# A change to a kernel

A Trainium2 kernel in raw Bass. Each change is traced through the code before it is run; then its result is given, and at the end why.

## The inputs

From the reference program:

~~~python
D_MODEL = 1024
BATCH = 1
SEQ = 256
DEPTH = 2
DEC_BATCH = 8
DEC_SEQ = 16
PAST_LEN = 256
CHUNK = 64
N_HEADS = 16
HEAD_DIM = D_MODEL // N_HEADS
D_FF = 2816
CONV_K = 31
N_A = DEPTH // 2
N_B = DEPTH - N_A
N_SUB = 3
ALPHA = float((2 * DEPTH) ** 0.25)
BETA = float((8 * DEPTH) ** -0.25)
Q_BLOCK = 128
LN_EPS = 1e-5
kernel_name = 'yoco_conformer_fox_stream_step'
_drawn_inputs = setup_inputs
def setup_inputs(seed: int = 0) -> dict:
    key = jax.random.key(seed)
    ks = jax.random.split(key, 40)
    n = lambda i, shape, s: jax.random.normal(ks[i], shape, jnp.float32) * s
    D = D_MODEL
    return {
        'x_prompt': n(0, (BATCH, SEQ, D), 1.0),
        'x_sample': n(1, (DEC_BATCH, DEC_SEQ, D), 1.0),
        'cache_conv': n(2, (N_A, DEC_BATCH, CONV_K - 1, D), 0.5),
        'cache_k': n(3, (DEC_BATCH, PAST_LEN, N_HEADS, HEAD_DIM), 1.0),
        'cache_v': n(4, (DEC_BATCH, PAST_LEN, N_HEADS, HEAD_DIM), BETA),
        'cache_logf': jax.nn.log_sigmoid(3.0 + n(5, (DEC_BATCH, PAST_LEN, N_HEADS), 1.0)),
        'c_prompt': n(6, (BATCH, D), 1.0),
        'c_sample': n(7, (DEC_BATCH, D), 1.0),
        'w_ada': n(8, (DEPTH, D, N_SUB * 3 * D), 0.1 * D ** -0.5),
        'b_ada': n(9, (DEPTH, N_SUB * 3 * D), 0.01),
        'ln_g': 1.0 + n(10, (DEPTH, N_SUB, D), 0.01),
        'ln_b': n(11, (DEPTH, N_SUB, D), 0.01),
        'ffn_w_gate': n(12, (DEPTH, 2, D, D_FF), D ** -0.5),
        'ffn_w_up': n(13, (DEPTH, 2, D, D_FF), D ** -0.5),
        'ffn_w_down': n(14, (DEPTH, 2, D_FF, D), BETA * D_FF ** -0.5),
        'pw1_w': n(15, (N_A, D, 2 * D), D ** -0.5),
        'pw1_b': n(16, (N_A, 2 * D), 0.01),
        'dw_w': n(17, (N_A, CONV_K, D), CONV_K ** -0.5),
        'dw_b': n(18, (N_A, D), 0.01),
        'conv_ln_g': 1.0 + n(19, (N_A, D), 0.01),
        'conv_ln_b': n(20, (N_A, D), 0.01),
        'pw2_w': n(21, (N_A, D, D), BETA * D ** -0.5),
        'pw2_b': n(22, (N_A, D), 0.01),
        'w_ada_kv': n(23, (D, 2 * D), 0.1 * D ** -0.5),
        'b_ada_kv': n(24, (2 * D,), 0.01),
        'w_k': n(25, (D, D), D ** -0.5),
        'w_v': n(26, (D, D), BETA * D ** -0.5),
        'w_f': n(27, (D, N_HEADS), D ** -0.5),
        'b_f': jnp.linspace(1.0, 6.0, N_HEADS, dtype=jnp.float32) + n(28, (N_HEADS,), 0.01),
        'w_q': n(29, (N_B, D, D), D ** -0.5),
        'w_o': n(30, (N_B, D, D), BETA * D ** -0.5),
    }
def setup_inputs(seed=0):
    import zlib
    import numpy as np
    out = dict(_drawn_inputs(seed))
    spreads = {}
    factors = {'cache_logf': 8.0,
     'b_ada': 3.721,
     'pw1_b': 5.351,
     'dw_b': 8.0,
     'conv_ln_g': 8.0,
     'conv_ln_b': 8.0,
     'pw2_b': 7.823,
     'b_ada_kv': 3.964}
    for name, (base, spread) in spreads.items():
        noise = np.random.default_rng([zlib.crc32(name.encode()), seed]).standard_normal(out[name].shape)
        drawn = base * np.exp(spread * noise) if base else spread * noise
        out[name] = __import__('jax').numpy.asarray(drawn.astype(out[name].dtype))
    for name, factor in factors.items():
        out[name] = (out[name] * factor).astype(out[name].dtype)
    return out
~~~

## The kernel

This version passes the check below. Parts that the changes do not touch are left out, as marked.

~~~python
from contextlib import ExitStack
import numpy as np
import concourse.bass as bass
from concourse import mybir
F32 = mybir.dt.float32
F32R = mybir.dt.float32r
ALU = mybir.AluOpType
ACT = mybir.ActivationFunctionType
AX = mybir.AxisListType
P = 128
D = 1024
KT = D // P
SEQ = 256
DB, DS = 8, 16
T = SEQ + DB * DS
FF = 2816
FT = FF // P
PAST = 256
H, HD = 16, 64
CK = 31
HIST = CK - 1
QUADS = (CK + 3) // 4
UROW = HIST + SEQ + DB * (HIST + DS)
UW = UROW + 2
UR = UROW - 2
NG = 1 + DB
# ... lines 27 to 29 left out
RING = 4
NB32 = T // 32
DOWN_K = ((0, 8), (8, 7), (15, 7))
FFN_UNITS = 2 * FT + 3 * KT
# ... lines 34 to 37 left out
U_PW2 = U_PW1 + 2 * KT
# ... lines 39 to 42 left out
U_Q = U_FFN2 + FFN_UNITS
U_O = U_Q + KT
# ... lines 45 to 64 left out
N_PAR = PAR["_end"][1]
PARTS = ((0, 1), (1, 1), (2, 2), (4, 2), (6, 2))
C_ID, C_ONES, C_SELH, C_MP, C_MS, C_HEAD = 0, 128, 256, 512, 640, 656
N_CONST = 664
# ... lines 69 to 83 stand in the diff
    for s, places in enumerate(PLACES):
        for kq, place in enumerate(places):
            before = seen.setdefault(place, [])
            uses.append((len(before), before[-1] if before else None))
            before.append(4 * s + kq)
    return uses
PIECE_USES = _piece_uses()
def build_program(nc, W, ADA0, ADA, par_d, con_d, x_d, c_d, conv_d, cw_d, kt_d, v_d, lf_d, wf_d,
                  y_o, kT_o, v_o, lf_o, conv_o, nc_d):
    with ExitStack() as ctx:
        place = [(nc.sbuf_base + 31) // 32 * 32]
        def at(name, shape, offset, dt=F32):
            return nc.alloc_sbuf_tensor_at(name, shape, dt, offset=offset)
# ... lines 97 to 101 left out
        def sem(name):
            return ctx.enter_context(nc.semaphore(name))
        xa = sb("xa", [P, KT, T])
        z = sb("z", [P, KT, T])
        hH = sb("hH", [P, KT, T], F32R)
        hL = sb("hL", [P, KT, T], F32R)
# ... lines 108 to 110 left out
        araw = sb("araw", [P, 2, 2, 512])
        hid = place[0]
        hidH = sb("hidH", [P, FT, T], F32R)
        hidL = sb("hidL", [P, FT, T], F32R)
        BLK = KT * T * 4
# ... lines 116 to 119 left out
        o4 = hid + 4 * KT * UW + 8 * QUADS * P
# ... lines 121 to 130 left out
        hH_off = hH.manual_sbuf_range[0]
        lfA = at("lfA", [H, NCUM], hH_off)
# ... lines 133 to 137 left out
        lf_l = at("lf_l", [H, T], hL_off)
        lf_m = at("lf_m", [H, T], hL_off + 4 * T)
        lf_e = at("lf_e", [H, T], hL_off + 8 * T)
        lf_g = at("lf_g", [H, T], hL_off + 12 * T)
        lf_n = at("lf_n", [H, T], hL_off + 16 * T)
        q32 = at("q32", [P, KT, T], hid)
# ... lines 144 to 153 stand in the diff
        par = sb("par", [P, N_PAR])
        con = sb("con", [P, C_SELH])
        conR = sb("conR", [P, N_ROUND], F32R)
        mods = sb("mods", [P, KT * N_VEC, NG])
# ... lines 158 to 165 left out
        sg = sb("sg", [P, 2, T])
        tmp = sb("tmp", [P, 2, T])
        epS = sb("epS", [P, 2, DB * DS])
        zs = sb("zs", [P, T])
        rstd = sb("rstd", [P, T])
        mS = sb("mS", [P, T])
# ... lines 172 to 174 left out
        sqs = sb("sqs", [P, T])
        eps = sb("eps", [P, 1])
        adaT = sb("adaT", [P, 4, 32])
        qbd = sb("qbd", [P, 2, KT, 2 * DS])
        nmx = sb("nmx", [P, 4, 2])
        rsm = sb("rsm", [P, 4, 2])
        rin = sb("rin", [P, 4, 2])
        mT = at("mT", [P, NB32, 32], zs.manual_sbuf_range[0])
# ... lines 183 to 190 stand in the diff
        sg_off = sg.manual_sbuf_range[0]
        prS = [at("prS0", [P, NK], sg_off), at("prS1", [P, 512], sg_off + 4 * NK), at("prS2", [P, NK], hid + 65536),
# ... lines 193 to 198 stand in the diff
        MEAN, VAR, ADB = bank[6], bank[4], bank[7]
        def pcol(name, c=0, n=1):
            a = PAR[name][0]
            return par[:, bass.ds(a + c, n)]
        par_in, wf_in, con_in, x_in, c_in, convc_in, lf_in, conv_out = (sem(n) for n in (
            "par_in", "wf_in", "con_in", "x_in", "c_in", "convc_in", "lf_in", "conv_out"))
        land_in = [sem(f"land_in{i}") for i in range(FIRST_CHUNKS)]
        w_in = [sem(f"w_in{i}") for i in range(RING)]
# ... lines 207 to 213 stand in the diff
        z_ready = sem("z_ready")
        c_mm, cs_done, xc_done, xcp_done, y0_done = (sem(n) for n in (
            "c_mm", "cs_done", "xc_done", "xcp_done", "y0_done"))
        sq_done, sqs_done, ys_done, mean_ok, var_ok = (sem(n) for n in (
            "sq_done", "sqs_done", "ys_done", "mean_ok", "var_ok"))
        ms_done, sd_done = sem("ms_done"), sem("sd_done")
        vr_done, rs_done, zc_done, zn_done = (sem(n) for n in (
            "vr_done", "rs_done", "zc_done", "zn_done"))
        mt_done, vt_done, m2_done, rc_done = (sem(n) for n in ("mt_done", "vt_done", "m2_done", "rc_done"))
        ab0_done, ab_done, hp_done, hs1_done, hs_done, hh_done, hl_done, xa_done = (sem(n) for n in (
            "ab0_done", "ab_done", "hp_done", "hs1_done", "hs_done", "hh_done", "hl_done", "xa_done"))
        sm_done = sem("sm_done")
        gm_done = sem("gm_done")
        ep1_done = sem("ep1_done")
        sg_done = [sem(f"sg_done{i}") for i in range(4)]
        prod = [sem(f"prod{i}") for i in range(4)]
        hidh = [sem(f"hidh{i}") for i in range(4)]
        hidl = [sem(f"hidl{i}") for i in range(4)]
        hist_ok, sig_done, u_done, cv_mm, convst_ok = (sem(n) for n in (
            "hist_ok", "sig_done", "u_done", "cv_mm", "convst_ok"))
        taps_in = [sem(f"taps_in{i}") for i in range(2)]
        u4_in = [sem(f"u4_in{i}") for i in range(3)]
        silu_done = sem("silu_done")
# ... lines 237 to 245 stand in the diff
        s_mm, nm_done, p_done, ri_done, pn_done, t_mm, pt_done, pv_mm, pv_free = (sem(n) for n in (
            "s_mm", "nm_done", "p_done", "ri_done", "pn_done", "t_mm", "pt_done", "pv_mm", "pv_free"))
        y_done = sem("y_done")
        GATE_VEC = [V_L0 + 2, V_L0 + 5, V_L0 + 8, V_L1 + 2, V_L1 + 5, V_L1 + 8]
        MODS = [(-1, 0, V_L0, False), (0, 1, V_L0 + 3, False), (2, 2, V_L0 + 6, False),
                (3, 3, V_KV, True), (3, 3, V_L1, False), (4, 4, V_L1 + 3, False), (5, 5, V_L1 + 6, False)]
        M_S0, M_S1, M_PW2, M_S2, M_KV, M_S3, M_S4, M_O, M_S5 = range(9)
        FFN_M = [M_S0, M_S2, M_S3, M_S5]
# ... lines 254 to 276 stand in the diff
        def last_in(places, s):
            return eaten(max(4 * b + kq for b in s for kq in range(4) if PLACES[b][kq][0] in places))
        def shifted_rows(queue, d, t):
# ... lines 280 to 282 left out
        block = ctx.enter_context(nc.Block())
        @block.sync
        def _(sp):
# ... lines 286 to 289 left out
            def w_units(n, count, wait=True):
                for j in range(count):
                    w_unit(n + j, j % RING, wait)
            def piece(s, kq):
                place, before = PLACES[s][kq], PIECE_USES[4 * s + kq][1]
                if before is not None and place[:3] == "raw":
                    sp.wait_ge(a_mm, eaten(before))
                sp.dma_start(piece_tile(place), ADA[4 * s + kq]).then_inc(piece_in[place], 16)
            def loop_piece(s, kq):
                sp.wait_ge(a_mm, 4 * s + kq + 1)
                sp.dma_start(araw[:, kq % 2], ADA[4 * s + kq]).then_inc(piece_in[RAW4[kq]], 16)
            def ffn(fi):
                u, (s, n_up, n_down) = FFN_U[fi], FFN_ADA[fi]
# ... lines 303 to 314 stand in the diff
                        w_units(u + 2 * RING + RING * i, RING)
                if fi == 3:
                    with sp.Fori(0, 5) as i:
                        w_units(u + 48 + RING * i, RING)
                    return
                gap = FFN_GAP[fi]
# ... lines 321 to 342 left out
            for p, c in enumerate(FIRST):
                for j in range(2):
                    sp.dma_start(land[:, c, j], ADA0[2 * c + j]).then_inc(land_in[c], 16)
                if p == 1:
                    sp.dma_start(z[:], x_d).then_inc(x_in, 16)
                    w_units(U_FFN0, RING, wait=False)
# ... lines 349 to 355 left out
            def conv_tile(d):
                sp.wait_ge(u_done, 2 + d + 1)
                if d > 2:
                    sp.wait_ge(cv_mm, d - 2)
                for t in range(2):
                    shifted_rows(sp, d, t)
                if d > 1:
                    sp.wait_ge(cv_mm, d - 1)
# ... lines 364 to 368 left out
            for i in range(4):
# ... lines 370 to 373 left out
                if i == 2:
                    piece(B_CONV, 2)
                    piece(B_CONV, 3)
# ... lines 377 to 389 stand in the diff
                piece(B_PW2_GAP[1], kq)
            sp.wait_ge(conv_out, 16)
            for kq in range(4):
                piece(B_PW2_GAP[2], kq)
            ffn(1)
            sp.wait_ge(a_mm, last_in("H", FFN_GAP[1]))
# ... lines 396 to 438 stand in the diff
                sp.wait_ge(pv_mm, AT["s", b - 2] + 1)
                stream_v(b)
                new_v(b)
            w_units(U_O + RING, RING)
            piece(B_O_GAP[0], 0)
            piece(B_O_GAP[0], 1)
            sp.wait_ge(pv_free, NJ)
            for s, kq in ((0, 2), (0, 3), (1, 0), (1, 1), (1, 2), (1, 3)):
                piece(B_O_GAP[s], kq)
            ffn(3)
# ... lines 449 to 454 left out
        def _(pool):
            g = nc.gpsimd
            g.memset(qbd[:], 0.0).then_inc(init_pool, 1)
            def center(n, q):
                pool.wait_ge(cs_done, n + 1)
                if q == 2:
                    pool.wait_ge(xa_done, KT * (n + (n == 0)))
                if q == 0:
                    g.tensor_tensor(z[:, 0, :], z[:, 0, :], cS[:], ALU.subtract).then_inc(y0_done, 1)
                else:
                    ks = slice(2 * q, 2 * q + 2)
                    g.tensor_tensor(xa[:, ks, :], xa[:, ks, :], cS[:].unsqueeze(1).to_broadcast([P, 2, T]),
                                    ALU.subtract).then_inc(xcp_done, 1)
            def add_tile(n, k):
                pool.wait_ge(z_ready, 2 + KT * n + k + 1)
                if k == 2:
                    g.tensor_tensor(zs[:], z[:, 1, :], z[:, 2, :], ALU.add).then_inc(ys_done, 1)
                elif k > 2:
                    pool.wait_ge(ys_done, 5 * n + k - 2)
                    g.tensor_tensor(zs[:], zs[:], z[:, k, :], ALU.add).then_inc(ys_done, 1)
            def add_square(n, k):
                pool.wait_ge(sq_done, KT * n + k + 1)
                if k == 1:
                    g.tensor_tensor(sqs[:], sqb[:, 0], sqb[:, 1], ALU.add).then_inc(sqs_done, 1)
                else:
                    pool.wait_ge(sqs_done, 6 * n + k - 1)
                    g.tensor_tensor(sqs[:], sqs[:], sqb[:, k % 2], ALU.add).then_inc(sqs_done, 1)
# ... lines 482 to 487 left out
            def modulate(mi):
# ... lines 489 to 492 left out
                for k0, nk in PARTS:
# ... lines 494 to 500 left out
                    dd = streams(dst[:, ks, SEQ:T])
                    g.tensor_tensor(dd, streams(z[:, ks, SEQ:T]),
                                    over_tokens(Am[:, mi % 2, ks, 1:NG], nk), ALU.mult).then_inc(hs1_done, nk)
# ... lines 504 to 506 left out
            def residual(e):
                for k in range(KT):
                    c = e * KT + k
                    g.tensor_scalar(xa[:, k, :], z[:, k, :], gA[:, c:c + 1], bA[:, c:c + 1],
                                    ALU.mult, ALU.add).then_inc(xa_done, 1)
# ... lines 512 to 518 left out
            g.memset(uF[:, :, UROW:UW], 0.0).then_inc(hist_ok, 1)
# ... lines 520 to 539 left out
            pool.wait_ge(hl_done, 8 * M_KV + 8)
# ... lines 541 to 545 left out
            def block_q(b):
                for hh in range(2):
                    rows = slice(HD * hh, HD * hh + HD)
                    g.tensor_copy(qbd[rows, b % 2, :, DS * hh:DS * hh + DS],
                                  q32[rows, :, SEQ + DS * b:SEQ + DS * b + DS]).then_inc(qbd_done, 1)
                    pool.wait_ge(qbd_done, 2 * b + hh + 1)
            def pair_q(i):
                for hh in range(2):
                    rows = slice(HD * hh, HD * hh + HD)
                    g.tensor_copy(qP[rows, i % 2, hh, :], q32[rows, i, 0:SEQ]).then_inc(qp_done, 1)
                    pool.wait_ge(qp_done, 2 * i + hh + 1)
# ... lines 557 to 574 left out
        def _(act):
            a = nc.scalar
            def refill(n, slot, wait_used=True):
                if wait_used:
                    act.wait_ge(w_used, n - (RING - 1))
                act.wait_ge(w_in[slot], landed(n, slot))
                a.activation(wH[:, slot, :], raw[:, slot, :], ACT.Copy).then_inc(w_hi, 1)
# ... lines 582 to 601 left out
            def split_h(m, mi, src, dst):
                if mi:
                    act.wait_ge(ab_done, mi)
                if mi in (1, 5):
                    act.wait_ge(a_mm, last_in("H", FFN_GAP[mi // 2]))
                for k0, nk in PARTS:
# ... lines 608 to 620 left out
                    a.activation(dst[:, k0:k0 + nk, :], src[:, k0:k0 + nk, :], ACT.Copy).then_inc(hh_done, nk)
                    if mi == 0 and k0 == 1:
                        for n in range(RING):
                            refill(n, n, wait_used=False)
            def ffn(fi):
                u = FFN_U[fi]
                def gate_up(i):
                    for j in range(2):
                        f, n = 2 * i + j, u + 4 * i + 2 * j
                        act.wait_ge(w_used, n + 1)
                        act.wait_ge(prod[fi], f + 1)
                        a.activation(sg[:, j, :], bank[2 * j][:, 0:T], ACT.Silu).then_inc(sg_done[fi], 1)
                        refill(n + RING, 2 * j)
                        refill(n + RING + 1, 2 * j + 1)
                        act.wait_ge(prod[fi], f + 3)
                        a.activation(hidH[:, f, :], tmp[:, j, :], ACT.Copy).then_inc(hidh[fi], 1)
# ... lines 637 to 658 left out
            a.activation(conR[:, P:N_ROUND], conS[:], ACT.Copy).then_inc(conr_done, 1)
# ... lines 660 to 662 left out
            act.wait_ge(hl_done, 8 * M_S1 + 8)
            for d in range(KT):
# ... lines 665 to 674 left out
                if d > 2:
                    act.wait_ge(cv_mm, d - 2)
# ... lines 677 to 685 left out
            act.wait_ge(a_mm, last_in("H", B_CONV_GAP))
            for k0, nk in PARTS:
                act.wait_ge(zn_done, KT * 1 + k0 + nk)
                for k in range(k0, k0 + nk):
                    a.activation(h32[:, k, :], z[:, k, :], ACT.Silu, bias=pcol("cln_b", k),
                                 scale=pcol("cln_g", k)).then_inc(silu_done, 1)
                act.wait_ge(silu_done, k0 + nk)
                a.activation(hH[:, k0:k0 + nk, :], h32[:, k0:k0 + nk, :], ACT.Copy).then_inc(hh_done, nk)
# ... lines 694 to 708 left out
            for i in range(2):
                if i == 1:
                    act.wait_ge(lf_chain, 1)
                    a.activation(lf_e[:], lf_e[:], ACT.Exp, scale=-1.0).then_inc(lfe_done, 1)
                    act.wait_ge(lfe_done, 1)
                    a.activation(lf_g[:], lf_e[:], ACT.Ln, bias=1.0).then_inc(lfg_done, 1)
                for j in range(RING):
                    n = U_K + RING * i + j
# ... lines 717 to 742 stand in the diff
                    b, w = buffer(n, half), width(kind, half)
                    act.wait_ge(nm_done, 2 * n + half + 1)
                    if n >= 2:
                        act.wait_ge(t_mm, 2 * n - 4 + half + 1)
                    for hh in range(2 if kind == "p" else 1):
                        op = a.activation(prS[b][:, hh * w:hh * w + w], bank[b][:, hh * w:hh * w + w], ACT.Exp,
                                          bias=nmx[:, b, hh:hh + 1], accum_out=rsm[:, b, hh:hh + 1])
                    op.then_inc(p_done, 1)
            def evac_t(n):
                kind, _ = JOBS[n]
# ... lines 753 to 771 stand in the diff
                    act.wait_ge(pv_free, NJ)
                a.activation(hH[:, k0:k0 + nk, :], z[:, k0:k0 + nk, :], ACT.Copy).then_inc(hh_done, nk)
            projected(U_O, 5)
            split_h(M_S5, 6, h32, hH)
# ... lines 776 to 783 left out
        def _(dve):
# ... lines 785 to 790 left out
            def refill(n, slot):
                dve.wait_ge(w_hi, n + 1)
                v.tensor_tensor(wL[:, slot, :], raw[:, slot, :], wH[:, slot, :].bitcast(F32), ALU.subtract)\
                    .then_inc(w_lo, 1)
            def modulation(s, bank=ADB):
                dve.wait_ge(a_mm, 4 * s + 6)
# ... lines 797 to 800 left out
                v.tensor_tensor(mods[:, bass.ds(k, 4), :], adaT[:, :, 0:NG],
                                pcol("b_ada", k, 4).unsqueeze(2).to_broadcast([P, 4, NG]), ALU.add).then_inc(a_mod, 1)
            def first_modulation(p):
# ... lines 804 to 810 left out
                v.tensor_tensor(mods[:, k:k + 2, :], adaT[:, 0:2, 0:NG],
                                pcol("b_ada", k, 2).unsqueeze(2).to_broadcast([P, 2, NG]), ALU.add).then_inc(a0_mod, 1)
            def center(n, k0, nk):
                dve.wait_ge(cs_done, n + 1)
                v.tensor_tensor(xa[:, k0:k0 + nk, :], xa[:, k0:k0 + nk, :],
                                cS[:].unsqueeze(1).to_broadcast([P, nk, T]), ALU.subtract).then_inc(xc_done, 1)
            def normalise(n, h=None, gap=(), second=bank[5]):
# ... lines 818 to 822 left out
                def scaled(k0, nk):
                    ks = slice(k0, k0 + nk)
                    dve.wait_ge(zc_done, KT * n + k0 + nk)
                    v.tensor_tensor(z[:, ks, :], z[:, ks, :],
                                    rstd[:].unsqueeze(1).to_broadcast([P, nk, T]), ALU.mult).then_inc(zn_done, nk)
                dve.wait_ge(ms_done, n + 1)
                v.transpose(mT[:].rearrange("p b c -> p (b c)"), mS[:]).then_inc(mt_done, 1)
# ... lines 830 to 835 left out
                v.tensor_tensor(vC[:, 1], vT[:, :, 0], vC[:, 0], ALU.subtract).then_inc(vr_done, 1)
# ... lines 837 to 848 left out
                if h:
                    if gap:
                        dve.wait_ge(a_mm, last_in("HL", gap) if any(PLACES[s][1][0] in "HL" for s in gap) else 2)
# ... lines 852 to 865 left out
            def prepare_first(pair):
# ... lines 867 to 870 left out
                shift, scale = mods[:, 2 * pair:2 * pair + 2, :], mods[:, KT + 2 * pair:KT + 2 * pair + 2, :]
# ... lines 872 to 876 left out
            def prepare(mi):
                _, e, vec, _ = MODS[mi]
                dve.wait_ge(a_mod, 1 + 2 * (vec + 2) - FIRST_CHUNKS // 2)
                shift, scale = mods[:, KT * vec:KT * vec + KT, :], mods[:, KT * vec + KT:KT * vec + 2 * KT, :]
# ... lines 881 to 927 left out
            def ffn(fi):
# ... lines 929 to 952 left out
                dve.wait_ge(xa_done, KT * (r + 1))
                for dd in range(KT):
# ... lines 955 to 966 left out
                    dve.wait_ge(w_used, u + 2 * FT + 3 * dd + 3)
# ... lines 968 to 975 left out
            dve.sem_inc(a_mm, 2)
# ... lines 977 to 980 left out
            for fi in range(4):
                dve.sem_inc(prod[fi], 2)
# ... lines 983 to 997 left out
            def conv_out_tile(d):
                dve.wait_ge(cv_mm, d + 1)
                dve.wait_ge(xa_done, KT + d + 1)
# ... lines 1001 to 1003 left out
                else:
                    dve.wait_ge(cs_done, 2)
                    v.scalar_tensor_tensor(z[:, d, :], acc, b, cS[:], ALU.add, ALU.subtract).then_inc(z_ready, 1)
# ... lines 1007 to 1023 left out
            def projected(u, r, n_ln, with_bias, gap):
                gate(r)
                dve.wait_ge(xa_done, KT * (r + 1))
# ... lines 1027 to 1052 left out
            step(v.tensor_copy(lfS[:, :, PAST:NK], lf_n[:, SEQ:T].rearrange("h (b t) -> h b t", b=DB)))
            one_row = pcol("ln_g", 0)[0:H, :]
            for b in range(DB):
                v.tensor_tensor_scan(lfS[:, b], one_row.to_broadcast([H, NK]), lfS[:, b], 0.0,
                                     ALU.mult, ALU.subtract).then_inc(ncum_done, 1)
# ... lines 1058 to 1069 stand in the diff
                for half in range(2):
                    b, w = buffer(n, half), width(kind, half)
                    dve.wait_ge(s_mm, 2 * n + half + 1)
                    if kind == "p":
# ... lines 1074 to 1078 left out
            def norm(n):
                kind, _ = JOBS[n]
# ... lines 1081 to 1092 left out
            def out(n):
                kind, i = JOBS[n]
                dve.wait_ge(pv_mm, n + 1)
# ... lines 1096 to 1101 left out
            def out_stream(n):
                _, b = JOBS[n]
                dve.wait_ge(turn_mm, b + 1)
                for hh in range(2):
                    rows = slice(HD * hh, HD * hh + HD)
# ... lines 1107 to 1115 stand in the diff
                if n < NJ:
                    row_max(n)
                if 2 <= n < NJ + 2:
# ... lines 1119 to 1126 stand in the diff
            projected(U_O, 4, 5, False, B_O_GAP)
            ffn(3)
        @block.tensor
        def _(pe):
# ... lines 1131 to 1133 left out
            def unit(n, slot, out, movH, movL, k0=0, nk=8, start=True, stop=True, ready=None):
                pe.wait_ge(w_lo, n + 1)
                for k in range(nk):
                    if ready is not None and k % 2 == 0:
                        pe.wait_ge(hl_done, KT * ready + k + 2)
                    for q, (w, m) in enumerate(((wH, movH), (wH, movL), (wL, movH))):
                        op = mm(out, tile_w(w, slot, k), m[:, k0 + k, :],
                                start=start and k == 0 and q == 0, stop=stop and k == nk - 1 and q == 2)
                op.then_inc(w_used, 1)
            def lead(n0, movH, movL, ready, before={}):
# ... lines 1144 to 1148 left out
                for k in range(KT - 2):
                    if k in before:
                        before[k]()
                    if k < 2:
                        pe.wait_ge(hl_done, KT * ready + k + 1)
                    elif k % 2 == 0:
                        pe.wait_ge(hl_done, KT * ready + k + 2)
# ... lines 1156 to 1159 left out
                pe.wait_ge(hl_done, KT * ready + KT)
# ... lines 1161 to 1168 left out
            def ada_piece(kq, tile, bank=ADB):
                for kk in range(2):
                    op = four_blocks(bank, P, tile[:, kk], 2 * kq + kk, kq + kk == 0, kq + kk == 4)
                op.then_inc(a_mm, 1)
            def body_piece(s, kq):
                if kq == 0:
                    pe.wait_ge(a_tv, s + 1)
                pe.wait_ge(piece_in[RAW4[kq]], 16 * PIECE_USES[4 * s + kq][0] + 16)
                ada_piece(kq, araw[:, kq % 2])
            def loop_piece(s, s0, kq):
                if kq == 0:
                    pe.wait_ge(a_tv, s + 1)
                pe.wait_ge(piece_in[RAW4[kq]], 32 * (s - s0) + 16 * PIECE_USES[4 * s0 + kq][0] + 16)
                ada_piece(kq, araw[:, kq % 2])
            def gap_block(n, s, place, second=bank[5]):
# ... lines 1184 to 1188 left out
                for kq, where in enumerate(PLACES[s]):
                    pe.wait_ge(piece_in[where], 16 * PIECE_USES[4 * s + kq][0] + 16)
# ... lines 1191 to 1205 left out
            def ffn(fi):
                u, (s, n_up, n_down) = FFN_U[fi], FFN_ADA[fi]
                m = FFN_M[fi]
                def gate_up(i, block=None, half=0):
                    for j in range(2):
                        f, n = 2 * i + j, u + 4 * i + 2 * j
# ... lines 1212 to 1218 stand in the diff
                if n_up:
                    with pe.Fori(0, n_up) as i:
                        gate_up(2 * i + 1, s + i, 0)
                        gate_up(2 * i + 2, s + i, 1)
                if n_up < 5:
                    with pe.Fori(2 * n_up + 1, 11) as i:
                        gate_up(i)
                for dd in range(KT):
                    pe.wait_ge(z_ready, KT * FFN_LN[fi] + dd + 1)
                    for j, (k0, nk) in enumerate(DOWN_K):
                        n = u + 2 * FT + 3 * dd + j
# ... lines 1230 to 1237 stand in the diff
            pe.wait_ge(con_in, 32)
            pe.wait_ge(cact_ok, 1)
            def first_pair(pair):
# ... lines 1241 to 1252 left out
            def taps(d):
# ... lines 1254 to 1265 left out
                op.then_inc(cv_mm, 1)
            for d in range(KT):
                j, n = d % 2, U_PW1 + 2 * d
                if d == 0:
                    lead(U_PW1, hH, hL, M_S1)
                elif d > 1:
                    pe.wait_ge(u_done, d + 1)
                    unit(n, 2 * j, bank[2 * j][:, 0:T], hH, hL)
# ... lines 1274 to 1280 stand in the diff
            taps(KT - 2)
            taps(KT - 1)
            pe.wait_ge(u_done, 2 + KT)
            stats(1, B_CONV_GAP, bank[3])
# ... lines 1285 to 1297 left out
            pe.wait_ge(a_tv, FFN_GAP[1][2] + 2)
# ... lines 1299 to 1322 left out
            pe.wait_ge(a_tv, FFN_GAP[2][2] + 2)
            pe.wait_ge(conr_done, 1)
            def scores(n):
                kind, i = JOBS[n]
                s = i % 2
                if n == 0:
                    pe.wait_ge(ka_in, 16)
                    pe.wait_ge(ncr_done, 1)
                if n < 2:
                    pe.wait_ge(q_done, 2 * n + 2)
                if kind == "p":
                    pe.wait_ge(qp_done, 2 * i + 2)
                else:
                    pe.wait_ge(ncr_done, 2)
                    pe.wait_ge(sk_in[s], 16 * (i // 2) + 16)
                    pe.wait_ge(qbd_done, 2 * i + 2)
                    if i == 0:
                        pe.wait_ge(kn_in, 16)
                for half in range(2):
# ... lines 1342 to 1360 left out
                    op.then_inc(s_mm, 1)
            def transposes(n):
                kind, _ = JOBS[n]
                for half in range(2):
                    pe.wait_ge(pn_done, 2 * n + half + 1)
                    w = 2 * width(kind, half) if kind == "p" else NK
                    for c0 in range(0, w, P):
                        m = min(P, w - c0)
                        op = nc.tensor.transpose(bank[4 + half][0:m, c0:c0 + P],
                                                 prS[buffer(n, half)][:, c0:c0 + m], ident)
# ... lines 1371 to 1379 stand in the diff
                for half in range(2):
                    pe.wait_ge(pt_done, 2 * n + half + 1)
                    cols = slice(P * half, P * half + P)
                    if kind == "p":
                        for hh in range(2):
                            rows = slice(HD * hh, HD * hh + HD)
# ... lines 1386 to 1398 left out
                op.then_inc(pv_mm, 1)
            def turn(n):
                _, b = JOBS[n]
                pe.wait_ge(pv_free, n + 1)
                pe.wait_ge(turned, b)
                for half in range(2):
# ... lines 1405 to 1413 stand in the diff
                if n >= 3 and JOBS[n - 3][0] == "s":
                    turn(n - 3)
                if 2 <= n < NJ + 2:
# ... lines 1417 to 1424 stand in the diff
    k, n = w.shape[0] // P, w.shape[1] // P
    return w.reshape(k, P, n, P).transpose(2, 1, 0, 3)
def _cols(a):
# ... lines 1428 to 1470 left out
def kernel(**inputs):
# ... lines 1472 to 1497 left out
    arrays = {
# ... lines 1499 to 1505 left out
        "v_d": i["cache_v"].reshape(DB, PAST, D),
        "lf_d": np.ascontiguousarray(i["cache_logf"].transpose(2, 0, 1)),
        "wf_d": np.ascontiguousarray(i["w_f"].reshape(KT, P, H).transpose(1, 0, 2)),
    }
    outs = {"y_o": (P, KT, T), "kT_o": (P, KT, T), "v_o": (T, D), "lf_o": (H, T), "conv_o": (P, KT, HIST * NG)}
# ... lines 1511 to 1517 stand in the diff
        return np.asarray(a).transpose(2, 1, 0).reshape(-1, D)
    y, k, v, lf, cv = rows(r["y_o"]), rows(r["kT_o"]), r["v_o"], r["lf_o"].T, rows(r["conv_o"])
    return (y[:SEQ].reshape(1, SEQ, D), y[SEQ:].reshape(DB, DS, D),
            cv[:HIST].reshape(1, 1, HIST, D),
            k[:SEQ].reshape(1, SEQ, H, HD), v[:SEQ].reshape(1, SEQ, H, HD), lf[:SEQ].reshape(1, SEQ, H),
            cv[HIST:].reshape(1, DB, HIST, D),
            k[SEQ:].reshape(DB, DS, H, HD), v[SEQ:].reshape(DB, DS, H, HD), lf[SEQ:].reshape(DB, DS, H))
~~~

## The check

Each version is built for the chip and then run in the instruction-level simulator with its race detector on. The run must end, and the outputs must be finite and agree with the reference within bounds. A version can fail by a data race, a semaphore race, a deadlock, NaN or inf, wrong values, a read of memory that it has not written, or a refusal by the build. The simulator fills memory that was never written with NaN and refuses most reads of bytes that still belong to an earlier tile.

## Change 1, to the kernel above

~~~diff
--- before.py
+++ after.py
@@ -69,15 +69,17 @@
 R_SELH, R_MP, R_MS, R_HEAD = (P + c - C_SELH for c in (C_SELH, C_MP, C_MS, C_HEAD))
 N_ROUND = P + N_CONST - C_SELH
 NCUM, NCS = DB * NK + SEQ, DB * NK
-JOBS = (("p", 0), ("p", 1), ("p", 2), ("p", 3), ("s", 0), ("p", 4), ("s", 1), ("p", 5), ("s", 2), ("p", 6), ("s", 3),
-        ("p", 7), ("s", 4), ("s", 5), ("s", 6), ("s", 7))
+NCX = H * NCUM // P
+JOBS = (("p", 0), ("p", 1), ("s", 0), ("p", 2), ("s", 1), ("p", 3), ("s", 2), ("p", 4), ("s", 3), ("p", 5), ("s", 4),
+        ("p", 6), ("s", 5), ("p", 7), ("s", 6), ("s", 7))
 NJ = len(JOBS)
 AT = {job: n for n, job in enumerate(JOBS)}
 RAW4 = ("raw0", "raw1", "raw0", "raw1")
 GAP_A, GAP_B = ("raw0", "raw1", "H0", "H1"), ("H2", "L0", "L1", "L2")
+GAP_C = ("C0", "C1", "C2", "C3")
 GAP_E, GAP_D, GAP_F = ("E0", "E1", "E2", "E3"), ("raw0", "raw1", "D0", "D1"), ("D2", "D3", "D4", "D5")
-PLACES = (6 * [RAW4] + [GAP_A, GAP_B, GAP_E] + [RAW4] + [GAP_A, GAP_B] + [GAP_D, GAP_F, GAP_E]
-          + 7 * [RAW4] + [GAP_A, GAP_B, GAP_E] + 6 * [RAW4] + [GAP_A, GAP_B, GAP_E] + [GAP_D, GAP_F])
+PLACES = (6 * [RAW4] + [GAP_A, GAP_B, GAP_E] + [RAW4] + [GAP_A, GAP_B, GAP_C] + [GAP_D, GAP_F, GAP_E]
+          + 6 * [RAW4] + [GAP_A, GAP_B, GAP_E] + 6 * [RAW4] + [GAP_A, GAP_B, GAP_E] + [GAP_D, GAP_F])
 assert len(PLACES) == BLOCKS
 def _piece_uses():
     seen, uses = {}, []
@@ -144,10 +146,9 @@
         KA = at("KA", [P, KT, SEQ], hid + 12288)
         VA = at("VA", [P, 2, D], hid + 20480)
         qP = at("qP", [P, 2, 2, SEQ], hid + 28672)
-        Kn = at("Kn", [P, KT, DB * DS], hH_off + 4096)
+        Kn = at("Kn", [P, KT, DB * DS], araw.manual_sbuf_range[0])
         KTb = at("KTb", [P, 2, KT, PAST], hid + 32768)
         Vb = at("Vb", [P, 2, 2, D], hid + 49152)
-        PTq = at("PTq", [P, 2, 512], hid + 57344)
         PT = at("PT", [P, 2, 512], hH_off + 8192)
         Vn = at("Vn", [DS, 2, D], hL_off)
         assert 65536 + 4 * NK <= 2 * FT * T * 4
@@ -183,8 +184,8 @@
         vT = at("vT", [P, NB32, 32], sqb.manual_sbuf_range[0])
         ncR = at("ncR", [P, NCS + 2 * SEQ], zs.manual_sbuf_range[0])
         ncA = at("ncA", [P, NCS + 2 * SEQ], zs.manual_sbuf_range[0], F32R)
-        lfH = at("lfH", [H, NCUM], zs.manual_sbuf_range[0], F32R)
-        lfL = at("lfL", [H, NCUM], hid + 4 * BLK, F32R)
+        ncX, ncXL = at("ncX", [P, NCX], sqs.manual_sbuf_range[0]), at("ncXL", [P, NCX], rstd.manual_sbuf_range[0])
+        ncXH = at("ncXH", [P, NCX], mS.manual_sbuf_range[0], F32R)
         conS = at("conS", [P, N_CONST - C_SELH], sqb.manual_sbuf_range[0])
         assert zs.manual_sbuf_range[0] + 4 * (NCS + 2 * SEQ) <= eps.manual_sbuf_range[0]
         om = at("om", [P, 2, P], epS.manual_sbuf_range[0])
@@ -193,6 +194,9 @@
                at("prS3", [P, 512], sg_off + 4 * NK + 2048)]
         assert sg_off + 4 * NK + 4096 <= epS.manual_sbuf_range[0]
         assert place[0] <= nc.sbuf_usable_end, place[0] - nc.sbuf_usable_end
+        gap_c = [at(f"gapC{i}", [P, 2, 512], offset) for i, offset in enumerate(
+            (o4 + 48 * UW, hid + 4 * KT * UW, o4, sg.manual_sbuf_range[0]))]
+        assert o4 + 48 * UW + 4096 <= hid + 2 * FT * T * 4 and o4 + 4096 <= hid + 3 * BLK
         ident = con[:, C_ID:C_ID + P]
         ones = con[:, C_ONES:C_ONES + P]
         bank = [ctx.enter_context(nc.psum_tensor(f"bank{i}", [P, 512], F32)) for i in range(8)]
@@ -207,7 +211,7 @@
         w_hi = sem("w_hi")
         w_lo = sem("w_lo")
         w_used = sem("w_used")
-        piece_in = {p: sem(f"{p}_in") for p in ("raw0", "raw1", *GAP_B, *GAP_E, *GAP_F, "H0", "H1", "D0", "D1")}
+        piece_in = {p: sem(f"{p}_in") for p in ("raw0", "raw1", *GAP_B, *GAP_C, *GAP_E, *GAP_F, "H0", "H1", "D0", "D1")}
         a0_mm, a0_tv, a0_mod = (sem(n) for n in ("a0_mm", "a0_tv", "a0_mod"))
         a_mm, a_tv, a_mod = (sem(n) for n in ("a_mm", "a_tv", "a_mod"))
         cact_ok, init_dve, init_pool = sem("cact_ok"), sem("init_dve"), sem("init_pool")
@@ -237,9 +241,9 @@
         kf_done, vs_done, f_mm, lf_chain, lfe_done, lfg_done, ncum_done, lfo_done = (sem(n) for n in (
             "kf_done", "vs_done", "f_mm", "lf_chain", "lfe_done", "lfg_done", "ncum_done", "lfo_done"))
         kv_out, nc_out, fin_out = sem("kv_out"), sem("nc_out"), sem("fin_out")
-        nch_done, ncl_done, conr_done, nc_in, ncr_done = (sem(n) for n in (
-            "nch_done", "ncl_done", "conr_done", "nc_in", "ncr_done"))
-        q_done, qp_done, qbd_done, nc_zero = sem("q_done"), sem("qp_done"), sem("qbd_done"), sem("nc_zero")
+        nch_done, ncl_done, conr_done, ncp_in, ncs_in, ncr_done, ncx_in, ncx_out = (sem(n) for n in (
+            "nch_done", "ncl_done", "conr_done", "ncp_in", "ncs_in", "ncr_done", "ncx_in", "ncx_out"))
+        q_done, qp_done, qbd_done, nc_zero = (sem(n) for n in ("q_done", "qp_done", "qbd_done", "nc_zero"))
         ka_in, va_in, kn_in = sem("ka_in"), sem("va_in"), sem("kn_in")
         sk_in, sv_in = ([sem(f"{n}{i}") for i in range(2)] for n in ("sk_in", "sv_in"))
         turn_mm, turned = sem("turn_mm"), sem("turned")
@@ -254,23 +258,23 @@
         FFN_U = [U_FFN0, U_FFN1, U_FFN2, U_FFN3]
         FFN_LN = [0, 3, 4, 6]
         FFN_SUB = [0, 2, 3, 5]
-        FFN_ADA = [(0, 5, 1), (15, 5, 2), (25, 5, 1), (36, 0, 0)]
+        FFN_ADA = [(0, 5, 1), (16, 5, 1), (25, 5, 1), (36, 0, 0)]
         FFN_GAP = [(6, 7, 8), (22, 23, 24), (31, 32, 33), ()]
-        B_CONV, B_CONV_GAP, B_PW2_GAP, B_O_GAP = 9, (10, 11), (12, 13, 14), (34, 35)
+        B_CONV, B_CONV_GAP, B_PW2_GAP, B_O_GAP = 9, (10, 11, 12), (13, 14, 15), (34, 35)
         def streams(ap):
             return ap.rearrange("p k (b t) -> p k b t", b=DB)
         def width(kind, half):
             return P * (1 + half) if kind == "p" else NK
         def buffer(n, half):
             return 2 * (n % 2) + half
-        def rows_turned(n):
-            return PTq if n < 4 else PT
         def window(ap, q):
             return (ap[:, q:q + SEQ],
                     ap[:, HIST + SEQ:UROW].rearrange("p (b t) -> p b t", b=DB)[:, :, q:q + DS])
         def over_tokens(ap, k):
             return ap.unsqueeze(3).to_broadcast([P, k, DB, DS])
         def piece_tile(place):
+            if place in GAP_C:
+                return gap_c[int(place[-1])][:]
             return piece_at[place[:-1]][:, int(place[-1])]
         def eaten(q):
             return 2 + q + 1
@@ -303,12 +307,19 @@
                 if fi not in (0, 2):
                     w_units(u, RING)
                 w_units(u + RING, RING)
+                if fi == 2:
+                    sp.wait_ge(nch_done, 1)
+                    sp.dma_start(nc_d[0].rearrange("h (g n) -> (h g) n", g=P // H), ncXH[:].bitcast(F32))\
+                        .then_inc(ncx_out, 16)
+                    sp.wait_ge(ncl_done, 1)
+                    sp.dma_start(nc_d[1].rearrange("h (g n) -> (h g) n", g=P // H), ncXL[:]).then_inc(ncx_out, 16)
                 if n_up:
                     with sp.Fori(0, n_up) as i:
                         for half in range(2):
                             for j in range(2):
                                 for k in (2 * j, 2 * j + 1):
                                     w_unit(u + 2 * RING + 8 * i + 4 * half + k, k)
+                            for j in range(2):
                                 loop_piece(s + i, 2 * half + j)
                 if n_up < 5:
                     with sp.Fori(2 * n_up, 10) as i:
@@ -377,13 +388,18 @@
                 elif i == 3:
                     piece(B_CONV_GAP[0], 0)
                     piece(B_CONV_GAP[0], 1)
+                    piece(B_CONV_GAP[2], 0)
             conv_tile(KT - 1)
-            w_units(U_PW2 + RING, RING)
             sp.wait_ge(w_used, U_PW2)
             for s, kq in ((0, 2), (0, 3), (1, 0), (1, 1), (1, 2), (1, 3)):
                 piece(B_CONV_GAP[s], kq)
+            sp.wait_ge(cv_mm, KT - 1)
+            for kq in range(1, 4):
+                piece(B_CONV_GAP[2], kq)
+            w_units(U_PW2 + RING, RING)
             sp.wait_ge(convst_ok, 1)
             sp.dma_start(conv_o, conv_st[:]).then_inc(conv_out, 16)
+            sp.wait_ge(a_mm, last_in("C", B_CONV_GAP))
             for kq in range(4):
                 piece(B_PW2_GAP[0], kq)
             for kq in range(4):
@@ -396,43 +412,43 @@
             sp.dma_start(lfS[:, :, 0:PAST], lf_d).then_inc(lf_in, 16)
             w_units(U_K + RING, 2 * RING)
             sp.wait_ge(ncum_done, NG)
+            sp.dma_start(nc_d[2], lfA[:]).then_inc(nc_out, 16)
             sp.dma_start(lf_o, lf_n[:]).then_inc(lfo_done, 16)
-            sp.wait_ge(nch_done, 1)
-            sp.dma_start(nc_d[0], lfH[:].bitcast(F32)).then_inc(nc_out, 16)
-            sp.wait_ge(ncl_done, 1)
-            sp.dma_start(nc_d[1], lfL[:].bitcast(F32)).then_inc(nc_out, 16)
             w_units(U_V + RING, 2 * RING)
+            sp.wait_ge(nc_out, 16)
+            sp.dma_start(ncX[:], nc_d[2].rearrange("h (g n) -> (h g) n", g=P // H)).then_inc(ncx_in, 16)
             sp.wait_ge(kf_done, KT)
             sp.dma_start(kT_o, kF[:]).then_inc(kv_out, 16)
             sp.wait_ge(vs_done, 6)
             sp.dma_start(v_o.rearrange("(t p) n -> p t n", p=P), vS[:]).then_inc(kv_out, 16)
             ffn(2)
             w_units(U_Q + RING, RING)
-            sp.wait_ge(kv_out, 32)
-            sp.wait_ge(nc_out, 32)
-            sp.wait_ge(hl_done, 8 * M_S4 + 8)
             def stream_k(b):
                 sp.dma_start(KTb[:, b % 2], kt_d[b]).then_inc(sk_in[b % 2], 16)
             def stream_v(b):
                 sp.dma_start(Vb[:, b % 2], v_d[b].rearrange("(t p) n -> p t n", p=P)).then_inc(sv_in[b % 2], 16)
             def new_v(b):
                 sp.dma_start(Vn[:, b % 2], v_o[SEQ + DS * b:SEQ + DS * b + DS, :]).then_inc(sv_in[b % 2], 16)
+            sp.wait_ge(kv_out, 32)
+            sp.dma_start(KA[:], kT_o[:, :, 0:SEQ]).then_inc(ka_in, 16)
+            sp.dma_start(VA[:], v_o[0:SEQ, :].rearrange("(t p) n -> p t n", p=P)).then_inc(va_in, 16)
+            sp.wait_ge(a_mm, last_in("rE", FFN_GAP[2]))
+            sp.dma_start(Kn[:], kT_o[:, :, SEQ:T]).then_inc(kn_in, 16)
+            sp.wait_ge(ncx_out, 32)
             sp.wait_ge(nc_zero, 1)
             sp.dma_start(ncR[0:H, NCS:].rearrange("p (h s) -> p h s", h=2),
-                         nc_d[:, :, NCS:].rearrange("a (k h) s -> (a k) h s", h=2)).then_inc(nc_in, 16)
-            sp.dma_start(KA[:], kT_o[:, :, 0:SEQ]).then_inc(ka_in, 16)
-            sp.dma_start(ncR[0:2 * H, 0:NCS], nc_d[:, :, 0:NCS].rearrange("a h n -> (a h) n")).then_inc(nc_in, 16)
-            sp.dma_start(VA[:], v_o[0:SEQ, :].rearrange("(t p) n -> p t n", p=P)).then_inc(va_in, 16)
+                         nc_d[0:2, :, NCS:].rearrange("a (k h) s -> (a k) h s", h=2)).then_inc(ncp_in, 16)
+            sp.wait_ge(nc_zero, 2)
+            sp.dma_start(ncR[0:2 * H, 0:NCS], nc_d[0:2, :, 0:NCS].rearrange("a h n -> (a h) n")).then_inc(ncs_in, 16)
+            sp.wait_ge(hl_done, 8 * M_S4 + 8)
             stream_k(0)
+            stream_v(0)
+            stream_k(1)
+            stream_v(1)
             w_units(U_O, RING)
-            stream_k(1)
-            sp.dma_start(Vb[:, 0], v_d[0].rearrange("(t p) n -> p t n", p=P)).then_inc(sv_in[0], 16)
             sp.wait_ge(w_used, U_O)
-            sp.dma_start(Kn[:], kT_o[:, :, SEQ:T]).then_inc(kn_in, 16)
             new_v(0)
             new_v(1)
-            sp.wait_ge(pv_mm, 4)
-            stream_v(1)
             for b in range(2, DB):
                 sp.wait_ge(s_mm, 2 * AT["s", b - 2] + 2)
                 stream_k(b)
@@ -717,26 +733,23 @@
                     act.wait_ge(w_used, n + 1)
                     a.activation(kF[:, RING * i + j, :], bank[j][:, 0:T], ACT.Copy).then_inc(kf_done, 1)
                     refill(n + RING, j)
-            act.wait_ge(ncum_done, NG)
-            a.activation(lfH[:], lfA[:], ACT.Copy).then_inc(nch_done, 1)
-            act.wait_ge(ncl_done, 1)
+            act.wait_ge(nc_out, 16)
             split_h(M_S3, 4, kv32, hH)
             for half in range(2):
                 for j in range(RING):
                     n = U_V + RING * half + j
                     refill(n + RING, j)
-                if half == 0:
-                    act.wait_ge(nc_out, 32)
                 for t in range(3):
                     a.activation(vS[:, t, half * 512:(half + 1) * 512], bank[3 * half + t][:, :], ACT.Copy)\
                         .then_inc(vs_done, 1)
+            act.wait_ge(ncx_in, 16)
+            a.activation(ncXH[:], ncX[:], ACT.Copy).then_inc(nch_done, 1)
             act.wait_ge(kv_out, 32)
             ffn(2)
             split_h(M_S4, 5, h32, hH)
             def query(k):
                 act.wait_ge(w_used, U_Q + k + 1)
-                a.activation(q32[:, k, :], bank[min(k, 4) if k < RING else 7][:, 0:T], ACT.Copy, scale=HD ** -0.5)                    .then_inc(q_done, 1)
-                refill(U_Q + k + RING, k % RING)
+                a.activation(q32[:, k, :], bank[k if k < RING else 7 - k % 2][:, 0:T], ACT.Copy, scale=HD ** -0.5)                    .then_inc(q_done, 1)
             def soft(n):
                 kind, i = JOBS[n]
                 for half in range(2):
@@ -753,19 +766,26 @@
                 for half in range(2):
                     w = 2 * width(kind, half) if kind == "p" else 3 * P
                     act.wait_ge(t_mm, 2 * n + half + 1)
-                    a.activation(rows_turned(n)[:, half, 0:w], bank[4 + half][:, 0:w], ACT.Copy).then_inc(pt_done, 1)
-            act.wait_ge(nc_in, 32)
+                    a.activation(PT[:, half, 0:w], bank[4 + half][:, 0:w], ACT.Copy).then_inc(pt_done, 1)
+            for k in range(RING):
+                query(k)
+                refill(U_Q + RING + k, k)
+            act.wait_ge(ncp_in, 16)
             a.activation(ncA[:, NCS:], ncR[:, NCS:], ACT.Copy).then_inc(ncr_done, 1)
-            for k in range(RING + 1):
-                query(k)
-            a.activation(ncA[:, 0:NCS], ncR[:, 0:NCS], ACT.Copy).then_inc(ncr_done, 1)
+            query(RING)
+            query(RING + 1)
             for n in range(NJ + 1):
                 if n < NJ:
                     soft(n)
                 if n > 0:
                     evac_t(n - 1)
-                if RING + 1 + n < KT:
-                    query(RING + 1 + n)
+                if n == 0:
+                    query(RING + 2)
+                    query(RING + 3)
+                    act.wait_ge(ncs_in, 16)
+                    a.activation(ncA[:, 0:NCS], ncR[:, 0:NCS], ACT.Copy).then_inc(ncr_done, 1)
+                if 0 <= n - 4 < RING:
+                    refill(U_O + n - 4, n - 4)
             act.wait_ge(turned, DB)
             for k0, nk in PARTS:
                 if k0 == 4:
@@ -1058,12 +1078,12 @@
             v.tensor_tensor_scan(lfP, one_row.to_broadcast([H, SEQ]), lf_n[:, 0:SEQ], 0.0,
                                  ALU.mult, ALU.subtract).then_inc(ncum_done, 1)
             modulate(4)
-            dve.wait_ge(nch_done, 1)
-            v.tensor_tensor(lfL[:], lfA[:], lfH[:].bitcast(F32), ALU.subtract).then_inc(ncl_done, 1)
             dve.wait_ge(lfo_done, 16)
             rest_h(M_S3, kv32, hH, hL)
             for n in range(U_V + RING, U_FFN2 + RING):
                 refill(n, n % RING)
+            dve.wait_ge(nch_done, 1)
+            v.tensor_tensor(ncXL[:], ncX[:], ncXH[:].bitcast(F32), ALU.subtract).then_inc(ncl_done, 1)
             ffn(2)
             def row_max(n):
                 kind, _ = JOBS[n]
@@ -1107,9 +1127,9 @@
                     src = bank[7][rows, 0:2 * P].rearrange("p (k c) -> p k c", k=KT)
                     op = v.tensor_copy(z[rows, :, SEQ + DS * b:SEQ + DS * b + DS], src[:, :, DS * hh:DS * hh + DS])
                 op.then_inc(turned, 1)
-            dve.wait_ge(xa_done, 5 * KT - 1)
-            v.memset(ncR[:], 0.0).then_inc(nc_zero, 1)
-            for n in range(U_Q + RING, U_O + 1):
+            v.memset(ncR[:, NCS:], 0.0).then_inc(nc_zero, 1)
+            v.memset(ncR[:, 0:NCS], 0.0).then_inc(nc_zero, 1)
+            for n in range(U_Q + RING, U_O):
                 refill(n, n % RING)
             dve.wait_ge(xa_done, 5 * KT)
             for n in range(NJ + 3):
@@ -1119,8 +1139,8 @@
                     out(n - 2)
                 if n < NJ:
                     norm(n)
-                if n < RING - 1:
-                    refill(U_O + n + 1, n + 1)
+                if 0 <= n - 4 < RING:
+                    refill(U_O + n - 4, n - 4)
                 if n >= 3 and JOBS[n - 3][0] == "s":
                     out_stream(n - 3)
             rest_h(M_O, z, hH, hL)
@@ -1212,7 +1232,8 @@
                         pe.wait_ge(prod[fi], f + 1)
                         unit(n, 2 * j, bank[2 * j][:, 0:T], hH, hL)
                         unit(n + 1, 2 * j + 1, bank[2 * j + 1][:, 0:T], hH, hL)
-                        if block is not None:
+                    if block is not None:
+                        for j in range(2):
                             loop_piece(block, s, 2 * half + j)
                 lead(u, hH, hL, m, {0: first_two_pairs, 2: lambda: first_pair(2),
                                     4: lambda: first_pair(3)} if fi == 0 else {})
@@ -1230,8 +1251,9 @@
                         pe.wait_ge(hidl[fi], k0 + nk)
                         unit(n, (3 * dd + j) % RING, bank[4 + dd % 2][:, 0:T], hidH, hidL, k0, nk,
                              start=j == 0, stop=j == 2)
-                        if j > 0 and dd < 2 * n_down:
-                            body_piece(s + n_up + dd // 2, 2 * (dd % 2) + j - 1)
+                        if j == 2 and dd < 2 * n_down:
+                            for half in range(2):
+                                body_piece(s + n_up + dd // 2, 2 * (dd % 2) + half)
                         if j == 0 and dd == 1:
                             shift(FFN_LN[fi])
                 stats(FFN_LN[fi], FFN_GAP[fi])
@@ -1274,7 +1296,8 @@
                     if d == 3:
                         shift(1)
                     unit(n + 1, 2 * j + 1, bank[2 * j + 1][:, 0:T], hH, hL)
-                if 3 <= d < 7:
+                if d in (4, 6):
+                    body_piece(B_CONV, d - 4)
                     body_piece(B_CONV, d - 3)
                 if d > 1:
                     taps(d - 2)
@@ -1371,9 +1394,10 @@
                     op.then_inc(t_mm, 1)
             def values(n):
                 kind, i = JOBS[n]
-                s, turned_p = i % 2, rows_turned(n)
+                s, turned_p = i % 2, PT
                 if n == 0:
                     pe.wait_ge(va_in, 16)
+                    pe.wait_ge(q_done, KT)
                 if kind == "s":
                     pe.wait_ge(sv_in[s], 32 * (i // 2) + 32)
                 pe.wait_ge(pv_free, n)
@@ -1405,9 +1429,11 @@
                     op = nc.tensor.transpose(bank[7][:, P * half:P * half + P], om[:, half, :], ident)
                 op.then_inc(turn_mm, 1)
             def query(k):
-                pe.wait_ge(q_done, k)
-                unit(U_Q + k, k % RING, bank[7][:, 0:T], hH, hL)
+                if k > RING + 1:
+                    pe.wait_ge(q_done, k - 1)
+                unit(U_Q + k, k % RING, bank[7 - k % 2][:, 0:T], hH, hL)
             query(RING)
+            query(RING + 1)
             for n in range(NJ + 3):
                 if n < NJ:
                     scores(n)
@@ -1417,8 +1443,9 @@
                     values(n - 2)
                 if 1 <= n <= NJ:
                     transposes(n - 1)
-                if RING + 1 + n < KT:
-                    query(RING + 1 + n)
+                if n == 0:
+                    query(RING + 2)
+                    query(RING + 3)
             projected(U_O, 5, M_O, B_O_GAP)
             ffn(3)
 def _tiles(w):
@@ -1511,7 +1538,7 @@
     nc = bacc.Bacc("TRN2", target_bir_lowering=False, num_devices=1)
     args = [nc.dram_tensor(n, a.shape, F32, kind="ExternalInput").ap() for n, a in arrays.items()]
     args += [nc.dram_tensor(n, s, F32, kind="ExternalOutput").ap() for n, s in outs.items()]
-    args.append(nc.dram_tensor("nc_d", (2, H, NCUM), F32, kind="Internal").ap())
+    args.append(nc.dram_tensor("nc_d", (3, H, NCUM), F32, kind="Internal").ap())
     build_program(nc, *args)
     r = run(nc, [arrays], core_ids=[0]).results[0]
     def rows(a):
~~~

### Trace

1. The diff hunk by hunk.
 - JOBS is reordered, GAP_C is added, and PLACES gives block 12 to GAP_C.
 - `Kn` moves from `hH_off + 4096` to the start of `araw`. `PTq` goes.
 - `lfH`/`lfL` are replaced by `ncX`, `ncXL`, `ncXH` on `sqs`, `rstd`, `mS`.
 - `gap_c` places four tiles, over or behind the conv buffers and on `sg`; `piece_in` and `piece_tile` follow.
 - Semaphores `ncp_in`, `ncs_in`, `ncx_in`, `ncx_out` replace `nc_in`.
 - FFN_ADA and the gap tuples are renumbered.
 - SP: `ffn(2)` gains two stores; loop pieces are regrouped; C pieces are loaded; attention loads are reordered.
 - ACT: `ncXH` copy, queries on banks 7/6, one `PT`, U_O refills at n = 4..7.
 - DVE: `ncXL`, two memsets, the same late refills.
 - PE: ada pieces paired, query pairs on banks 7/6. `nc_d` gets a third plane.

2. Block numbering. 0-5 RAW4, 6-8 gaps, 9 RAW4, 10-12 A/B/C, 13-15 D/F/E, 16-21 RAW4, 22-24 gaps, 25-30 RAW4, 31-33 gaps, 34-35 D/F. FFN_ADA (16,5,1) covers 16-21 and (25,5,1) covers 25-30. The total is 36, consistent with the constants.

3. C tiles. UW = 656, so `o4` = hid + 20992 + 8192 = hid + 29184. C0 is at 29184 + 31488 = 60672 and ends at 64768, below 67584. C2 ends at 33280, below 3*BLK = 36864. Could C1 (first 4096 bytes of the 8192 between `uF` and `o4`) or C2 hit a conv tile in use? They are issued after `sp.wait_ge(cv_mm, KT - 1)`, so taps 0..6 are done. Tile 7 would use the odd taps buffer and, by 7 % 3, the second `u4` buffer, if those buffers rotate that way; their lines are left out. C3 on `sg` follows the `u_done` wait of 10 in `conv_tile(7)`. `sp.wait_ge(a_mm, last_in("C", B_CONV_GAP))` guards later loads.

4. Conv body pieces. PE takes (9,0) and (9,1) at d = 4, (9,2) and (9,3) at d = 6. SP at i = 2 waits for both of the first pair, which d = 4 supplies; before, the second of that pair was also eaten at d = 4. At i = 3 the later of the two waits still resolves at d = 6. No cycle shows here.

5. Cumulative gates. NCUM = 8*272 + 256 = 2432, NCX = 304, which fits in T = 384 columns. `nc_d[2]` is stored from `lfA`, `sp.wait_ge(nc_out, 16)` precedes the reload, and ACT waits for the same count before overwriting hH. `ncXH` waits `ncx_in`; `ncXL` waits `nch_done`; each store waits its producer.
 Who stops layer norm 4 from rewriting `mS` and `rstd` while the two stores read them? The only printed wait on `ncx_out` is SP's, after `ffn(2)` and the U_Q units. The Trainium skill's DMA page says completion is not FIFO per issuing engine, so later weight loads on the queue prove nothing. The lines of layer norm 4 that write `rstd` and `mS` are left out, so this remains a likely second race.

6. Query banks. k = 4, 5, 6, 7 go to 7, 6, 7, 6. k = 6 waits `q_done` 5 (tile 4 out of bank 7) and k = 7 waits 6 (tile 5 out of bank 6). PE `values(0)` waits `q_done` KT, and the first turn comes at n = 5. The reuse is ordered.

7. Late refills. At n = 4..7 ACT converts U_O + n - 4 after `evac_t(n - 1)`, and DVE waits for that `w_hi`. `evac_t(n-1)` needs `transposes(n-1)`, whose `pn_done` came in DVE iteration n-1. `values(n-2)` needs `pv_free` n-2, given by `out(n-3)` in iteration n-1. `w_used` up to U_O is reached by the queries at n = 0. No deadlock follows.

8. `Kn` in `araw`. `araw` is [P, 2, 2, 512], so one raw slot is 4096 bytes. `Kn` is 8*128*4 = 4096 bytes, exactly `araw[:, 0]`. Its load waits `a_mm` for block 33, so older raw pieces are eaten before it lands. PE waits `kn_in` at stream 0. One `Kn` holds all eight streams' new keys and is loaded once, so its columns for stream 7 are needed by the scores of ("s", 7).

9. Who writes raw0 next? B_O_GAP = (34, 35) and PLACES[34] is GAP_D, whose entries 0 and 1 are raw0 and raw1. SP issues `piece(B_O_GAP[0], 0)` right after `w_units(U_O + RING, RING)` and ahead of `sp.wait_ge(pv_free, NJ)`. The piece waits only for `eaten(before)`, where the previous raw0 use is in block 31, long finished.

10. Does the stream loop order it? AT for s0..s7 is 2, 4, 6, 8, 10, 12, 14, 15. At b = 2 SP waits `s_mm` 6 and `pv_mm` 3; at b = 4, `s_mm` 14 and `pv_mm` 7; at b = 7, `s_mm` 26 and `pv_mm` 13. `values(12)` is issued in PE iteration 14, after `scores(14)` but before `scores(15)`, which is in iteration 15. So a count of 13 says nothing about `scores(15)`, the last `Kn` reader.

11. Could the U_O + 4..7 weight loads close it? Lines 286 to 289 are left out. They need raw slots already converted, which occurs at n = 4..7. A wait on O units being used would come after all attention and would make the `pv_free` wait beneath redundant; `w_units(U_O, RING)` followed by an explicit `sp.wait_ge(w_used, U_O)` also points to a weaker wait. `scores(15)` in turn waits for `sk_in`, not for anything about the piece. The DMA write to `araw[:, 0]` and the PE read of `Kn` are therefore unordered. At the old address, `hH_off + 4096`, this piece did not touch `Kn`.

12. Forecast. The `Kn`/raw0 overlap should be reported as a data race near the end of attention. The `ncXH`/`ncXL` stores against layer norm 4 are a possible earlier race of the same kind. No deadlock or space refusal emerged. If the piece lands early the keys of stream 7 would also be wrong, but the detector speaks first.

Verdict before the run: it fails with a data race (chance of passing: 7 in 100).

### Result

The version failed with a data race.

~~~text
RaceCondition: Single-core race (core 0)
WRITE(araw_56) without proper synchronization with prior op READ(Kn_85) which is PE instruction #8236, but this WRITE is only synchronized with PE instructions through #8223. The current op is SDMA packets on HWDGE queue of SP (qSPDynamicHW) engines 0,1,2,3,4,5,6,7,8,9,10,11,12,13,14,15 (#529 on engine 0).
Prior Instruction I-11753 :  PE Matmult out=[dt.float32@bank2_set+256:[[512, 32], [1, 16]]] in=[dt.float32@Kn_85_set+112:[[1024, 128], [1, 16]], dt.float32@qbd_114_set+256:[[512, 128], [1, 32]]] start_tensor_calc=False stop_tensor_calc=True tile_size=(128, 32) tile_position=(0, 0) 
Current Instruction I-1050 :  SP DMACopy wait:S[a_mm]>=127 out=[dt.float32@araw_56_set:[[2048, 128], [1, 1024]]] in=[dt.float32@ADA_set+17825792:[[1024, 128], [1, 1024]]] queue=qSPDynamicHW mode=Copy oob_is_err=True cce_op=AluOpType.bypass single_packet=False ant_dge_precooked=True  update:S[raw0_in]+=16
~~~

## Trying a fix

Steps 9 to 11: the write is `piece(B_O_GAP[0], 0)`, ADA index 136, behind `a_mm` 127 only; the read is `scores(15)` at `Kn` column 112, stream 7. Moving `Kn` into `araw` set it off. The repair waits for `s_mm` 32 before this piece.

~~~diff
--- before.py
+++ after.py
@@ -457,4 +457,5 @@
                 new_v(b)
             w_units(U_O + RING, RING)
+            sp.wait_ge(s_mm, 2 * NJ)
             piece(B_O_GAP[0], 0)
             piece(B_O_GAP[0], 1)
~~~

Sixteen jobs give two `s_mm` increments each, so 32 closes after the last `Kn` read. SP has already issued every stream load, and no score needs this piece, so no new deadlock appears. The `ncXH`/`ncXL` stores are likely safe: later weight loads write behind their reads on each ring. What remains is a fault hidden in the output projection or last FFN, where left-out lines decide. Chance of passing: 87 in 100.

The patched version passed the check.

The run confirms that `s_mm` 32 orders the raw0 write after the last `Kn` read; the patched version was not run on a chip. It cures the fault and keeps the change. It gives up the early load of both pieces, though `araw[:, 1]` does not overlap `Kn`: `piece(B_O_GAP[0], 1)` could stand before the wait, which no run tested. The forecast on the `ncXH`/`ncXL` stores rests partly on left-out lines of `normalise`.

## Why change 1 failed

A write into reused bytes must be ordered after every earlier read of them, not only after the slot's previous staged piece. The message states the first half, and the code supplies the second. Before the change `Kn` stood at `hH_off + 4096`, away from raw0, so the old `a_mm` wait was enough.

A chip could be harmed: the Trainium skill's architecture page calls unsynced concurrent access to the same memory a real hazard, and an early piece would replace stream 7's new keys.

The trace in hindsight. The forecast before the run was right. Steps 8 to 10 decided it: one raw slot equals `Kn`, the piece waits only on block 31, and `pv_mm` 13 precedes `scores(15)`.

Step 5's doubt goes too far where it says that later weight loads prove nothing. Within one ring a later packet's write comes after an earlier packet's read, and the two stores only read `ncXH` and `ncXL`. A later load that has landed on the same rings therefore shows that those reads are over. Whether layer norm 4 stands behind such loads on every ring rests partly on left-out lines; the patched version keeps the stores unchanged and the checker found no race there.

Step 3 rested on unseen buffer rotation and did not examine when C0 is issued. Step 11 rested on left-out lines 286 to 289, and the result confirms that no wait in them covers the read. The pass of the patched version agrees with steps 4, 6 and 7 in the simulator.

To carry over. When a long-lived tile is moved onto a staging slot, find the next load into that slot and check that it is ordered after every reader of the tile, here up to `scores(15)`, and not only after the slot's previous staged piece. A wait on anything that is itself ordered after those readers serves as well.
